# A change to a kernel

A Trainium2 kernel in Tile. Each change is traced through the code before it is run; then its result is given, and at the end why.

## The inputs

From the reference program:

~~~python
D_MODEL = 1024
BATCH = 1
SEQ = 1024
DEPTH = 2
PLE_DIM = 256
SB_HEADS = 8
SB_HEAD_DIM = 64
SB_WIDTH = SB_HEADS * SB_HEAD_DIM
RW_HEADS = 8
RW_HEAD_DIM = 64
RW_WIDTH = RW_HEADS * RW_HEAD_DIM
RW_DECAY_LORA = 64
RW_AAA_LORA = 64
RW_GATE_LORA = 160
RW_GN_EPS = 64e-5
RW_IN = 3 * RW_WIDTH + RW_DECAY_LORA + RW_AAA_LORA + RW_GATE_LORA
HYB_IN = 3 * SB_WIDTH + RW_IN
HYB_OUT = SB_WIDTH + RW_WIDTH
MLA_HEADS = 16
MLA_NOPE = 64
MLA_ROPE = 32
MLA_V = 64
MLA_Q_RANK = 384
MLA_KV_RANK = 256
MLA_DOWN = MLA_Q_RANK + MLA_KV_RANK + MLA_ROPE
ROPE_THETA = 10000.0
FFN_DIM = 2816
CONV_WIDTH = 3
Q_BLOCK = 128
NORM_EPS = 1e-6
N_EVEN = (DEPTH + 1) // 2
N_ODD = DEPTH // 2
kernel_name = "hybrid_sb_rwkv7_mla_convglu"
F32 = jnp.float32
~~~

The reference program's inputs, by name, type and shape:

~~~text
x: float32 [1, 1024, 1024]
p: float32 [2, 1, 1024, 256]
positions: int32 [1, 1024]
attn_norm: float32 [2, 1024]
ffn_norm: float32 [2, 1024]
ffn_w_in: float32 [2, 1024, 5632]
ffn_conv_w: float32 [2, 3, 2816]
ffn_conv_b: float32 [2, 2816]
ffn_w_out: float32 [2, 2816, 1024]
ple_w_proj: float32 [2, 256, 1024]
ple_norm: float32 [2, 1024]
ple_gate_norm: float32 [2, 1024]
ple_w_gate: float32 [2, 1024, 1024]
hyb_w_in: float32 [1, 1024, 3360]
hyb_w_out: float32 [1, 1024, 1024]
rw_mu: float32 [1, 1824]
rw_w0: float32 [1, 512]
rw_w2: float32 [1, 64, 512]
rw_a0: float32 [1, 512]
rw_a2: float32 [1, 64, 512]
rw_g2: float32 [1, 160, 512]
rw_k_k: float32 [1, 512]
rw_k_a: float32 [1, 512]
rw_r_k: float32 [1, 8, 64]
rw_ln_w: float32 [1, 512]
rw_ln_b: float32 [1, 512]
mla_w_down: float32 [1, 1024, 672]
mla_q_norm: float32 [1, 384]
mla_kv_norm: float32 [1, 256]
mla_w_uq: float32 [1, 384, 1536]
mla_w_ukv: float32 [1, 256, 2048]
mla_w_o: float32 [1, 1024, 1024]
final_norm: float32 [1024]
~~~

## The kernel

This version passes the check below. Parts that the changes do not touch are left out, as marked.

~~~python
from contextlib import ExitStack
import numpy as np
import concourse.bacc as bacc
import concourse.bass as bass
import concourse.tile as tile
from concourse import mybir
from concourse.bass_utils import run_bass_kernel_spmd
from concourse.masks import make_identity
F32 = mybir.dt.float32
R = mybir.dt.float32r
I32 = mybir.dt.int32
BF = mybir.dt.bfloat16
AF = mybir.ActivationFunctionType
OP = mybir.AluOpType
AX = mybir.AxisListType
PSUM = bass.MemoryType.PSUM
P = 128
S = 1024
D = 1024
KD = D // P
BW = 512
NBLK = S // BW
FFN = 2816
NFT = FFN // P
NORM_EPS = 1e-6
GN_EPS = 64e-5
HEADS = 8
PAIRS = HEADS // 2
CH = 64
NCH = S // CH
LEAD = 1.0
AHEAD = 2
WAIT = 6
SB_COST = PAIRS * KD * (KD + 1) // 2
DECAY_C = float(np.exp(-0.5))
MLA_H = 16
QR = 384
KVR = 256
ROPE_HALF = 16
MLA_SCALE = 1.0 / float(np.sqrt(96.0))
COLS = {}
def _col_layout():
    at = 0
    for name, n in (
        ("attn_norm0", 8), ("attn_norm1", 8), ("ffn_norm0", 8), ("ffn_norm1", 8),
        ("ple_norm0", 8), ("ple_norm1", 8), ("ple_gate_norm0", 8), ("ple_gate_norm1", 8),
        ("final_norm", 8),
        ("conv_b0", NFT), ("conv_b1", NFT),
        ("conv_w00", NFT), ("conv_w01", NFT), ("conv_w02", NFT),
        ("conv_w10", NFT), ("conv_w11", NFT), ("conv_w12", NFT),
        ("mu_r", 4), ("mu_k", 4), ("mu_v", 4), ("mu_l", 1), ("mu_g", 2),
        ("w0", 4), ("a0", 4), ("k_k", 4), ("k_a", 4), ("r_k", 4), ("ln_w", 8), ("ln_b", 4),
        ("q_norm", 3), ("kv_norm", 2), ("inv_freq", 1), ("rope_sign", 1),
    ):
        COLS[name] = (at, n)
        at += n
    return at
NCOLS = _col_layout()
class Trunk:
    def __init__(self, ctx, tc, t):
        self.ctx, self.tc, self.nc, self.t = ctx, tc, tc.nc, t
    def constants(self):
        nc, tc = self.nc, self.tc
        cp = self.ctx.enter_context(tc.tile_pool(name="const", bufs=1))
        self.cols = cp.tile([P, NCOLS], F32, name="cols")
        nc.sync.dma_start(out=self.cols, in_=self.t["cols"])
        self.ident = cp.tile([P, P], F32, name="ident")
        make_identity(nc, self.ident)
        self.ones = cp.tile([P, P], F32, name="ones")
        nc.vector.memset(self.ones, 1.0)
        self.eps = cp.tile([P, 2], F32, name="eps")
        nc.vector.memset(self.eps[:, 0:1], NORM_EPS)
        nc.vector.memset(self.eps[:, 1:2], GN_EPS)
        self.identb = cp.tile([P, P], BF, name="identb")
        nc.vector.tensor_copy(out=self.identb, in_=self.ident)
        self.causal, self.before = [cp.tile([P, P], BF, name=n) for n in ("causal", "before")]
        for m, sign, cmp in ((self.causal, 1, OP.is_ge), (self.before, -1, OP.is_gt)):
            nc.vector.memset(m, 0.0)
            nc.gpsimd.affine_select(out=m, in_=m, pattern=[[sign, P]], base=0, channel_multiplier=-sign, compare_op=cmp, fill=-1e30)
    def col(self, name, i=0):
        at, n = COLS[name]
        return self.cols[:, at + i:at + i + 1]
    def sumsq_step(self, pool, acc, src, first):
        nc = self.nc
        if first:
            nc.scalar.activation(out=acc, in_=src, func=AF.Square)
        else:
            sq = pool.tile([P, BW], F32, name="sq", bufs=2)
            nc.scalar.activation(out=sq, in_=src, func=AF.Square)
            nc.vector.tensor_tensor(out=acc, in0=acc, in1=sq, op=OP.add)
    def rms_from(self, pool, psum, acc, n, out):
        nc = self.nc
        ps = psum.tile([P, BW], F32, name="mm")
        nc.tensor.matmul(ps, lhsT=self.ones, rhs=acc, start=True, stop=True)
        sd = pool.tile([P, BW], F32, name="sd", bufs=1)
        nc.scalar.activation(out=sd, in_=ps, func=AF.Sqrt, scale=1.0 / n, bias=self.eps[:, 0:1])
        nc.vector.reciprocal(out=out, in_=sd)
    def split(self, hi, lo, src, eng=None):
        nc = self.nc
        nc.scalar.copy(out=hi, in_=src)
        (eng or nc.gpsimd).tensor_tensor(out=lo, in0=src, in1=hi, op=OP.subtract)
    def split_scaled(self, hi, lo, src, g):
        nc = self.nc
        nc.scalar.activation(out=hi, in_=src, func=AF.Copy, scale=g)
        nc.vector.scalar_tensor_tensor(out=lo, in0=src, scalar=g, in1=hi, op0=OP.mult, op1=OP.subtract)
    def weights(self, wp, src, kt, m, tag="", rawbufs=None, bufs=None):
        nc = self.nc
        raw = wp.tile([P, kt, m], F32, name="wraw" + tag, bufs=rawbufs or self.wbufs[0])
        nc.sync.dma_start(out=raw, in_=src)
        bufs = bufs or self.wbufs[1]
        hi = wp.tile([P, kt, m], R, name="whi" + tag, bufs=bufs)
        lo = wp.tile([P, kt, m], R, name="wlo" + tag, bufs=bufs)
        self.split(hi, lo, raw)
        return hi, lo
    def mm3(self, ps, terms, first=True, last=True):
        nc = self.nc
        seq = []
        for (wh, wl), (xh, xl) in terms:
            seq += [(wh, xh), (wh, xl), (wl, xh)]
        for i, (w, x) in enumerate(seq):
            nc.tensor.matmul(ps, lhsT=w, rhs=x, start=first and i == 0, stop=last and i == len(seq) - 1)
    def linears(self, wp, pm, xs, jobs, major=False, before=None):
        ws = []
        for src, kt, m, evac in jobs:
            kp = min(kt, 4)
            ws.append([(k, kp, self.weights(wp, src[:, k:k + kp], kp, m)) for k in range(0, kt, kp)])
        blocks = [[b] for b in range(NBLK)] if major or len(jobs) > 1 else [range(NBLK)]
        for bl in blocks:
            got = []
            for (src, kt, m, evac), pieces in zip(jobs, ws):
                ps = {b: pm.tile([P, BW], F32, name="mm") for b in bl}
                for i, (k0, kp, (wh, wl)) in enumerate(pieces):
                    for b in bl:
                        xh, xl = xs[b]
                        self.mm3(ps[b][:m], [((wh[:, k], wl[:, k]), (xh[:, k0 + k], xl[:, k0 + k])) for k in range(kp)],
                                 first=i == 0, last=i == len(pieces) - 1)
                got.append((evac, ps))
            for b in bl:
                if before:
                    before(b)
                for evac, ps in got:
                    evac(b, ps[b])
    def operand(self, pool):
        return [(pool.tile([P, KD, BW], R, name="xh", bufs=NBLK), pool.tile([P, KD, BW], R, name="xl", bufs=NBLK))
                for b in range(NBLK)]
    def norm_split(self, pool, psum, h, xs, gname, row):
        accs, rb = [], []
        for b, (xh, xl) in enumerate(xs):
# ... lines 149 to 151 left out
            acc = row.tile([P, BW], F32, name="row")
# ... lines 153 to 155 left out
        def rms(b):
            rb.append(row.tile([P, BW], F32, name="row"))
            self.rms_from(pool, psum, accs[b], D, rb[b])
        return rb, rms
    def open_tail(self, ctx):
        tc = self.tc
        self.wbufs = 3, 6
        self.xp = ctx.enter_context(tc.tile_pool(name="x", bufs=NBLK))
        self.wp = ctx.enter_context(tc.tile_pool(name="w", bufs=2))
        self.sp = ctx.enter_context(tc.tile_pool(name="s", bufs=2))
        self.row = ctx.enter_context(tc.tile_pool(name="row", bufs=6))
        self.pm = ctx.enter_context(tc.tile_pool(name="mm", bufs=8, space=PSUM))
    def block_tile(self, i, dtype=F32):
        return self.mp.tile([P, BW], dtype, name="mh" if i % 2 == 0 else "ml", bufs=8)
# ... lines 170 to 176 left out
        def job(f):
            def ev(b, ps):
                bs = slice(b * BW, (b + 1) * BW)
                nc.vector.tensor_tensor(out=h[:, f, bs], in0=h[:, f, bs], in1=ps, op=OP.add)
            return t[name][f], KD, P, ev
        self.in_groups(xs, [job(f) for f in range(KD)])
    def in_groups(self, xs, jobs, head=3, tail=3, before=None):
        n = len(jobs)
        cuts = [0, head] + list(range(head + 1, n - tail + 1)) + [n]
        for a, b in zip(cuts, cuts[1:]):
            if a < b:
                self.linears(self.wp, self.pm, xs, jobs[a:b], before=None if a else before)
    def conv_glu(self, h, layer):
# ... lines 190 to 195 left out
        def gate_up(i):
            gt = sp.tile([P, 2 + S], F32, name="gt")
# ... lines 198 to 200 left out
            def gate(b, ps):
                nc.vector.tensor_tensor(out=gt[:, 2 + b * BW:2 + (b + 1) * BW], in0=ps, in1=rb[b], op=OP.mult)
            def up(b, ps):
                o = b * BW
                u = sp.tile([P, BW], F32, name="u")
                nc.vector.tensor_tensor(out=u, in0=ps, in1=rb[b], op=OP.mult)
                c0 = sp.tile([P, BW], F32, name="c0")
# ... lines 208 to 217 left out
        for c in range(NFT // group):
# ... lines 219 to 232 left out
            for b in range(NBLK):
                bs = slice(b * BW, (b + 1) * BW)
                for f in range(KD):
                    ps = pm.tile([P, BW], F32, name="mm")
# ... lines 237 to 239 left out
    def ple(self, h, layer):
        nc, t = self.nc, self.t
        wp, sp, pm = self.wp, self.sp, self.pm
        ph = [sp.tile([P, S], R, name="ph", tag="gt") for k in range(2)]
        pl = [[sp.tile([P, BW], R, name="pl", tag=("u", "c0")[k]) for b in range(NBLK)] for k in range(2)]
        for b in range(NBLK):
            bs = slice(b * BW, (b + 1) * BW)
            for k in range(2):
                praw = wp.tile([P, BW], F32, name="praw", tag="wraw", bufs=self.wbufs[0])
# ... lines 249 to 251 left out
        eacc = [self.row.tile([P, BW], F32, name="row") for b in range(NBLK)]
        for f in range(KD):
            wh, wl = self.weights(wp, t["ple_w_proj"][layer, f], 2, P)
            for b in range(NBLK):
                bs = slice(b * BW, (b + 1) * BW)
                ps = pm.tile([P, BW], F32, name="mm")
# ... lines 258 to 263 left out
        def before(b):
            rms(b)
            eb.append(self.row.tile([P, BW], F32, name="row"))
            self.rms_from(sp, pm, eacc[b], D, eb[b])
        def job(f):
            def ev(b, ps):
                bs = slice(b * BW, (b + 1) * BW)
                g = sp.tile([P, BW], F32, name="g", tag="u")
                nc.vector.tensor_tensor(out=g, in0=ps, in1=rb[b], op=OP.mult)
                nc.scalar.activation(out=g, in_=g, func=AF.Sigmoid)
                nc.vector.scalar_tensor_tensor(out=e[f][b], in0=e[f][b], scalar=self.col(f"ple_norm{layer}", f),
                                               in1=eb[b], op0=OP.mult, op1=OP.mult)
                nc.vector.tensor_tensor(out=g, in0=g, in1=e[f][b], op=OP.mult)
                nc.vector.tensor_tensor(out=h[:, f, bs], in0=h[:, f, bs], in1=g, op=OP.add)
            return t["ple_w_gate"][layer, f], KD, P, ev
        self.in_groups(xs, [job(f) for f in range(KD)], before=before)
    def final(self, h, out):
        nc, sp = self.nc, self.sp
        for b in range(NBLK):
            bs = slice(b * BW, (b + 1) * BW)
            acc = self.row.tile([P, BW], F32, name="row")
            r = self.row.tile([P, BW], F32, name="row")
# ... lines 286 to 293 left out
    def rope_tables(self, sp, cosb, sinb, ssgn):
# ... lines 295 to 304 left out
        half_pi = sp.tile([P, 1], F32, name="half_pi", bufs=1)
        nc.vector.memset(half_pi, float(np.pi / 2))
        for b in range(NBLK):
            bs = slice(b * BW, (b + 1) * BW)
            pos = sp.tile([P, BW], I32, name="pos", tag="u")
            nc.sync.dma_start(out=pos, in_=t["positions"][0:1, bs].to_broadcast((P, BW)))
            ang = sp.tile([P, BW], F32, name="ang", tag="u")
            nc.vector.tensor_copy(out=ang, in_=pos)
            nc.vector.tensor_scalar(out=ang, in0=ang, scalar1=self.col("inv_freq"), scalar2=None, op0=OP.mult)
            k = sp.tile([P, BW], F32, name="turns", tag="c0")
# ... lines 315 to 324 left out
    def mla_front(self, ctx, h, close_h):
        nc, tc, t = self.nc, self.tc, self.t
        wp, sp, pm, row = self.wp, self.sp, self.pm, self.row
        cosb, sinb = [sp.tile([P, S], F32, name=n, tag="gt") for n in ("cosb", "sinb")]
# ... lines 329 to 333 left out
        cp = ctx.enter_context(tc.tile_pool(name="mla_c", bufs=1, side="right"))
        qn = [cp.tile([P, 3, S], R, name=f"qn{i}") for i in range(2)]
        kvn = [cp.tile([P, 2, S], R, name=f"kvn{i}") for i in range(2)]
        krope = cp.tile([P, S], R, name="krope")
        def down(c, accs, f, src):
            def ev(b, ps):
                nc.vector.tensor_tensor(out=c[f][b], in0=ps, in1=rb[b], op=OP.mult)
                self.sumsq_step(sp, accs[b], c[f][b], f == 0)
            return t["mla_w_down"][src], KD, P, ev
        lat = []
        for nt in (3, 2):
            lat.append(([[self.block_tile(b) for b in range(NBLK)] for f in range(nt)],
                        [row.tile([P, BW], F32, name="row") for b in range(NBLK)]))
        def rotated(b, ps):
            bs = slice(b * BW, (b + 1) * BW)
            kr = self.block_tile(b)
            nc.vector.tensor_tensor(out=kr[64:], in0=ps[64:], in1=rb[b][64:], op=OP.mult)
            t1 = sp.tile([P, BW], F32, name="t1", tag="u")
            t2 = sp.tile([P, BW], F32, name="t2", tag="c0")
            nc.vector.tensor_tensor(out=t1[64:96], in0=kr[64:96], in1=cosb[64:96, bs], op=OP.mult)
            nc.vector.tensor_tensor(out=t2[64:96], in0=kr[96:128], in1=ssgn[b][96:128], op=OP.mult)
            nc.vector.tensor_tensor(out=t1[64:96], in0=t1[64:96], in1=t2[64:96], op=OP.add)
            self.split(krope[64:96, bs], krope[96:128, bs], t1[64:96], eng=nc.vector)
# ... lines 357 to 359 left out
        for (c, accs), dst, gname in zip(lat, (qn, kvn), ("q_norm", "kv_norm")):
            nt = len(c)
            for b in range(NBLK):
                bs = slice(b * BW, (b + 1) * BW)
                r = row.tile([P, BW], F32, name="row")
# ... lines 365 to 370 left out
    def mla_rope(self, qn, cosb, sinb):
# ... lines 372 to 374 left out
        for g in range(2):
            ws = [self.weights(wp, t["mla_w_uq"][8 + 2 * g + j], 3, P) for j in range(2)]
            for b in range(NBLK):
                bs = slice(b * BW, (b + 1) * BW)
                pr = []
                for wh, wl in ws:
                    ps = pm.tile([P, BW], F32, name="mm")
                    self.mm3(ps, [((wh[:, k], wl[:, k]), (qn[0][:, k, bs], qn[1][:, k, bs])) for k in range(3)])
                    pr.append(ps)
                a = [sp.tile([P, BW], F32, name=f"ra{j}", tag=("u", "c0")[j % 2]) for j in range(4)]
# ... lines 385 to 397 left out
    def mla_attention(self, qn, kvn, krope, qrope):
        nc, tc, t = self.nc, self.tc, self.t
        with ExitStack() as ctx:
            cp = ctx.enter_context(tc.tile_pool(name="at_c", bufs=1))
            wp = ctx.enter_context(tc.tile_pool(name="at_w", bufs=2))
            sp = ctx.enter_context(tc.tile_pool(name="at_s", bufs=2))
            qp = ctx.enter_context(tc.tile_pool(name="at_q", bufs=4))
            vp = ctx.enter_context(tc.tile_pool(name="at_v", bufs=2))
            pm = ctx.enter_context(tc.tile_pool(name="at_p", bufs=3, space=PSUM))
            ps_ = ctx.enter_context(tc.tile_pool(name="at_ps", bufs=3, space=PSUM))
            po = ctx.enter_context(tc.tile_pool(name="at_po", bufs=2, space=PSUM))
            mask = cp.tile([P, BW], F32, name="mask")
# ... lines 410 to 412 left out
            kh = [cp.tile([P, S], R, name=f"kh{i}") for i in range(4)]
            kl = [cp.tile([P, S], R, name=f"kl{i}") for i in range(4)]
# ... lines 415 to 419 left out
            def prep(p):
                if p % 2 == 0:
                    v = vp.tile([P, KD, 4 * 64], F32, name="v")
                    wh, wl = self.weights(wp, t["mla_w_uv"][p // 2], 2, 256, tag="v", rawbufs=1, bufs=1)
                    for tt in range(KD):
                        ts = slice(tt * P, (tt + 1) * P)
                        ps = pm.tile([P, BW], F32, name="mm")
# ... lines 427 to 429 left out
                qh = [qp.tile([P, S], R, name="qh") for e in range(2)]
                ql = [qp.tile([P, S], R, name="ql") for e in range(2)]
# ... lines 432 to 435 left out
                for (w, kt, src, dh, dl) in ((t["mla_w_uk"][p], 2, kvn, [kh[i] for i in ki], [kl[i] for i in ki]),
                                             (t["mla_w_uq"][p], 3, qn, qh, ql)):
                    wh, wl = self.weights(wp, w, kt, P, tag="q", rawbufs=2, bufs=2)
                    for b in range(NBLK):
                        bs = slice(b * BW, (b + 1) * BW)
                        ps = pm.tile([P, BW], F32, name="mm")
# ... lines 442 to 446 left out
                for e in range(2):
                    mx = sp.tile([P, 8, 2], F32, name="mx")
                    nm = sp.tile([P, 8], F32, name="nm")
                    for i in range(8):
                        for c in range(i // 4 + 1):
                            n = BW if c < i // 4 else (i % 4 + 1) * P
                            ps = pm.tile([P, BW], F32, name="mm")
# ... lines 454 to 457 left out
                            else:
                                junk = sp.tile([P, BW], mybir.dt.bfloat16, name="junk", bufs=1)
# ... lines 460 to 463 left out
                    pt = pm.tile([P, BW], F32, name="mm")
                    nc.tensor.transpose(out=pt[:8, :P], in_=nm, identity=self.ident)
                    nmr = sp.tile([P, P], R, name="nmr")
# ... lines 467 to 469 left out
            def attend(p):
                qh, ql, ki = q[p]
                v = vg[p // 2]
                for b in range(NBLK):
                    nj = 4 * (b + 1)
                    op_ = po.tile([P, BW], F32, name="o")
                    acc = [sp.tile([P, BW], F32, name=f"acc{e}") for e in range(2)]
                    w0 = [None, None]
                    for j in range(nj):
# ... lines 479 to 483 left out
                        for e in range(2):
                            s = ps_.tile([P, BW], F32, name="s")
# ... lines 486 to 490 left out
                            w = sp.tile([P, BW], F32, name="w", bufs=6)
# ... lines 492 to 506 left out
                    den = pm.tile([P, BW], F32, name="mm")
                    for e in range(2):
                        nc.tensor.matmul(den[64 * e:64 * e + 64], lhsT=self.ones[:, :64], rhs=acc[e], start=True, stop=True)
                    rec = sp.tile([P, BW], F32, name="rec")
# ... lines 511 to 519 left out
    def hybrid_constants(self, ctx):
        nc, tc, t = self.nc, self.tc, self.t
        cp = ctx.enter_context(tc.tile_pool(name="hconst", bufs=1))
        self.hc = c = {}
        c["omu"] = cp.tile([P, 19], F32, name="omu")
# ... lines 525 to 528 left out
        c["block"] = cp.tile([P, P], F32, name="block")
# ... lines 530 to 532 left out
        for name, cmp in (("after", OP.is_gt), ("from", OP.is_ge)):
            c[name] = m = cp.tile([P, CH], F32, name=name)
# ... lines 535 to 538 left out
        c["rk"] = cp.tile([P, PAIRS, P], F32, name="rk")
        for p in range(PAIRS):
            nc.vector.tensor_scalar(out=c["rk"][:, p], in0=c["block"], scalar1=self.col("r_k", p), scalar2=None, op0=OP.mult)
        c["egc"] = cp.tile([P, NCH, PAIRS], F32, name="egc")
# ... lines 543 to 547 left out
    def hybrid(self, h, close_h, open_blocks):
        with ExitStack() as ctx:
            self.hybrid_constants(ctx)
            self.hybrid_in(h, close_h)
            open_blocks()
            o = [[self.block_tile(b) for b in range(NBLK)] for k in range(KD)]
            self.hybrid_mix(o)
        return o
    def hybrid_in(self, h, close_h):
        nc, tc, t, hc, hd = self.nc, self.tc, self.t, self.hc, self.hd
        with ExitStack() as ctx:
            xp = ctx.enter_context(tc.tile_pool(name="hy_x", bufs=1))
            wp = ctx.enter_context(tc.tile_pool(name="hy_w", bufs=2))
            sp = ctx.enter_context(tc.tile_pool(name="hy_s", bufs=1))
            pm = ctx.enter_context(tc.tile_pool(name="hy_p", bufs=4, space=PSUM))
            pk = ctx.enter_context(tc.tile_pool(name="hy_pk", bufs=1, space=PSUM))
            pa = ctx.enter_context(tc.tile_pool(name="hy_pa", bufs=2, space=PSUM))
            row = ctx.enter_context(tc.tile_pool(name="hy_row", bufs=4))
            self.wbufs = 2, 3
            xs = self.operand(xp)
            lora = xp.tile([P, S], F32, name="lora")
            rb, rms = self.norm_split(sp, pm, h, xs, "attn_norm0", row)
            close_h()
            hc["keep"] = xp.tile([P, BW // CH, CH], F32, name="keep")
            nc.vector.memset(hc["keep"], 1.0)
            nc.vector.memset(hc["keep"][:, :, 0:1], 0.0)
            hc["wa"] = xp.tile([P, 512], F32, name="wa")
            nc.sync.dma_start(out=hc["wa"], in_=t["rw_wa"])
            tp = ctx.enter_context(tc.tile_pool(name="hy_t", bufs=1, side="right"))
            def mixed(src, m, mu, omu, done, first=False):
                pf = sp.tile([P, 1 + S], F32, name="pf", bufs=1)
                nc.vector.memset(pf[:m, 0:1], 0.0)
                def ev(b, ps):
                    o = b * BW
                    nc.vector.tensor_tensor(out=pf[:m, 1 + o:1 + o + BW], in0=ps[:m], in1=rb[b][:m], op=OP.mult)
                    part = sp.tile([P, BW], F32, name="part", tag="sq", bufs=2)
                    nc.scalar.activation(out=part[:m], in_=pf[:m, 1 + o:1 + o + BW], func=AF.Copy, scale=omu[:m])
                    out = done(b)
                    nc.vector.scalar_tensor_tensor(out=out[:m], in0=pf[:m, o:o + BW], scalar=mu[:m], in1=part[:m],
                                                   op0=OP.mult, op1=OP.add)
                self.linears(wp, pm, xs, [(src, KD, m, ev)], first, before=rms if first else None)
            mixed(t["hyb_w_in"][0], P, self.col("mu_l"), hc["omu"][:, 12:13], lambda b: lora[:, b * BW:(b + 1) * BW], first=True)
            nc.scalar.activation(out=lora[0:64], in_=lora[0:64], func=AF.Tanh)
            def rwkv(p):
                tiles = {}
                for j, (name, off) in enumerate((("r", 0), ("k", 4), ("v", 8))):
                    got = []
                    def done(b):
                        got.append(tp.tile([P, BW], F32, name="x" + name, bufs=2 if name == "v" else 4))
                        return got[-1]
                    mixed(t["hyb_w_in"][1 + 3 * p + j], P, self.col("mu_" + name, p), hc["omu"][:, off + p:off + p + 1], done)
                    tiles[name] = got
                for b in range(NBLK):
                    self.rwkv_prepare(tp, pk, pa, lora, p, b, tiles["v"][b], tiles["r"][b], tiles["k"][b])
            def gate_in():
                got = [[], []]
                for j, m in enumerate((P, 32)):
                    w = t["hyb_w_in"][1 + 3 * PAIRS] if m == P else t["hyb_w_gl"]
                    def done(b):
                        got[j].append(tp.tile([P, BW], F32, name="xg", tag="xr", bufs=4))
                        return got[j][-1]
                    mixed(w, m, self.col("mu_g", j), hc["omu"][:, 13 + j:14 + j], done)
                raw, gh, gl, raw1 = [tp.tile([P, 512], F32 if n[0] == "r" else R, name="g2" + n, tag="xk", bufs=4)
# ... lines 611 to 615 left out
                gs = tp.tile([P, 512], R, name="g2s", tag="xv", bufs=2)
                nc.scalar.copy(out=gs[:96], in_=raw1[:96])
                nc.vector.tensor_tensor(out=gs[32:64], in0=raw1[32:64], in1=gs[32:64], op=OP.subtract)
                for b in range(NBLK):
# ... lines 620 to 622 left out
                    xh, xl = [tp.tile([P, BW], R, name="sg" + n, tag="sg", bufs=2) for n in "hl"]
                    xs1 = tp.tile([P, BW], R, name="sgs", tag="a", bufs=2)
# ... lines 625 to 628 left out
                    for p in range(PAIRS):
                        cols = slice(p * P, (p + 1) * P)
                        ps = pa.tile([P, BW], F32, name="aux")
                        self.mm3(ps, [((gh[:, cols], gl[:, cols]), (xh, xl))], last=False)
                        nc.tensor.matmul(ps, lhsT=gs[:96, cols], rhs=xs1[:96], start=False, stop=True)
                        out = tp.tile([P, BW], F32, name="gate", tag="em", bufs=2)
                        nc.scalar.copy(out=out, in_=ps)
                        nc.sync.dma_start(out=hd["gate"][p, :, b * BW:(b + 1) * BW], in_=out)
            def stick(p):
                for j, name in enumerate(("sq", "sk", "sv")):
                    def ev(b, ps):
                        bs = slice(b * BW, (b + 1) * BW)
                        st = tp.tile([P, BW], F32, name="st", bufs=2)
                        nc.vector.scalar_tensor_tensor(out=st, in0=ps, scalar=0.125 if name == "sq" else 1.0, in1=rb[b],
                                                       op0=OP.mult, op1=OP.mult)
                        if name == "sv":
                            tr = pa.tile([P, BW], F32, name="aux")
                            for i in range(4):
                                nc.tensor.transpose(out=tr[:, i * P:(i + 1) * P], in_=st[:, i * P:(i + 1) * P], identity=self.ident)
                            st = tp.tile([P, BW], F32, name="stv", tag="vs", bufs=2)
                            nc.scalar.copy(out=st, in_=tr)
                            nc.sync.dma_start(out=hd[name][p, :, bs], in_=st)
                        else:
                            hl = [tp.tile([P, BW], R, name="st" + x) for x in "hl"]
# ... lines 653 to 669 left out
    def rwkv_prepare(self, tp, pk, pa, lora, p, b, v, r, k):
        nc, hc, hd = self.nc, self.hc, self.hd
        bs = slice(b * BW, (b + 1) * BW)
        n = BW // CH
        ch = lambda x: x.rearrange("p (c t) -> p c t", t=CH)
        cols = slice(p * P, (p + 1) * P)
        def temp(name, shape=None, bufs=1):
            return tp.tile(shape or [P, BW], F32, name=name, bufs=bufs)
        tr = pa.tile([P, BW], F32, name="aux")
# ... lines 679 to 688 left out
        for i, (dst, bias) in enumerate(((sg, "w0"), (a, "a0"))):
            rows = slice(64 * i, 64 * i + 64)
            ps = pa.tile([P, BW], F32, name="aux")
# ... lines 692 to 698 left out
        nc.vector.memset(ep[:, :, 0:1], 1.0)
        nc.scalar.activation(out=ep[:, :, 1:], in_=ch(gs), func=AF.Exp, scale=-DECAY_C)
        nc.scalar.activation(out=em, in_=gs, func=AF.Exp, scale=DECAY_C)
        nc.vector.tensor_copy(out=hc["egc"][:, b * n:(b + 1) * n, p], in_=ep[:, :, CH])
# ... lines 703 to 706 left out
        ps = pa.tile([P, BW], F32, name="aux")
        nc.tensor.matmul(ps, lhsT=hc["block"], rhs=sq, start=True, stop=True)
        nc.vector.tensor_scalar(out=sq, in0=ps, scalar1=1e-24, scalar2=None, op0=OP.max)
        nc.vector.reciprocal(out=sq, in_=sq)
        nc.vector.scalar_tensor_tensor(out=sq, in0=k, scalar=kk, in1=sq, op0=OP.mult, op1=OP.mult)
        nc.vector.tensor_tensor(out=ch(ar[:, 0]), in0=ch(sq), in1=ep[:, :, 0:CH], op=OP.mult)
        nc.vector.tensor_tensor(out=ch(ar[:, 1]), in0=ch(r), in1=ep[:, :, 1:], op=OP.mult)
        nc.vector.scalar_tensor_tensor(out=sg, in0=k, scalar=kk, in1=a, op0=OP.mult, op1=OP.mult)
        for e, rows in enumerate((slice(0, 64), slice(64, 128))):
            nc.gpsimd.tensor_tensor(out=bk[rows, :, 2 * e], in0=ch(sg)[rows], in1=ch(em)[rows], op=OP.mult)
        kn = temp("kn")
        nc.scalar.activation(out=kn, in_=a, func=AF.Identity, scale=self.col("k_a", p), bias=hc["omu"][:, 15 + p:16 + p])
        nc.vector.tensor_tensor(out=kn, in0=kn, in1=k, op=OP.mult)
        nc.gpsimd.tensor_tensor(out=bk[:, :, 1], in0=ch(kn), in1=ch(em), op=OP.mult)
        nc.vector.tensor_tensor(out=kn, in0=kn, in1=r, op=OP.mult)
        ps = pa.tile([P, BW], F32, name="aux")
        nc.tensor.matmul(ps, lhsT=hc["rk"][:, p], rhs=kn, start=True, stop=True)
        bv = tp.tile([P, BW], F32, name="bv", tag="sq")
# ... lines 725 to 732 left out
        for e in range(2):
            rows = slice(64 * e, 64 * e + 64)
            ps = pa.tile([P, BW], F32, name="aux")
            for c in range(n):
                nc.tensor.transpose(out=ps[:, c * CH:(c + 1) * CH], in_=bk[rows, c, e:e + 2].rearrange("p a t -> p (a t)"),
                                    identity=self.ident[rows, rows])
            (nc.vector.tensor_copy if e else nc.scalar.copy)(out=bks[:, e], in_=ch(ps))
            nc.sync.dma_start(out=hd["bk"][p, e, :, bs], in_=bks[:, e].rearrange("p c t -> p (c t)"))
        for c0 in range(0, n, 4):
# ... lines 742 to 745 left out
            for e in range(2):
                rows, other = slice(64 * e, 64 * e + 64), slice(64 - 64 * e, 128 - 64 * e)
                ps = pk.tile([P, 4, P], F32, name=f"pk{e}")
# ... lines 749 to 759 left out
    def rwkv_invert(self, tp, g):
        nc, hd = self.nc, self.hd
        H = CH // 2
        la = tp.tile([P, H, H], F32, name="la")
        x = tp.tile([P, H, H], F32, name="xinv")
# ... lines 765 to 773 left out
        for s in range(H - 1):
            m, w = H - 1 - s, s + 1
            tmp = tp.tile([P, H * H // 4], F32, name="itmp", bufs=2)
            prod = tmp[:, :m * w].rearrange("p (a b) -> p a b", b=w)
            nc.vector.tensor_tensor(out=prod, in0=la[:, s, s + 1:].unsqueeze(2).to_broadcast((P, m, w)),
                                    in1=x[:, s:s + 1, 0:w].to_broadcast((P, m, w)), op=OP.mult)
            nc.vector.tensor_tensor(out=x[:, s + 1:, 0:w], in0=x[:, s + 1:, 0:w], in1=prod, op=OP.subtract)
        xt = tp.tile([P, H, H], F32, name="xinvt", tag="la")
        nc.vector.tensor_copy(out=xt, in_=x.rearrange("p a b -> p b a"))
        xd = self.tc.dram_tile([2, P, H * H], F32, name=f"xinv{g}")
        for i, src in enumerate((x, xt)):
            nc.sync.dma_start(out=xd[i], in_=src.rearrange("p a b -> p (a b)"))
        return xd
    def rwkv_merge(self, tp, pa, g, xd):
        nc, hd = self.nc, self.hd
        H = CH // 2
        for p in range(2):
            full = tp.tile([P, NCH, CH], F32, name="xfull")
            a21 = tp.tile([P, NCH, H], F32, name="a21")
            x1 = tp.tile([P, NCH, H], F32, name="x1")
            px = tp.tile([P, NCH, H], F32, name="px")
            for e in range(2):
                row = 64 * e
                nc.gpsimd.memset(full[row + H:row + 2 * H, :, 0:H], 0.0)
                nc.sync.dma_start(out=a21[row:row + H], in_=hd["at"][2 * g + p, row:row + H].rearrange("s (c t) -> s c t", t=CH)[:, :, H:])
                for b in range(2):
                    lane = ((p * 2 + e) * 2 + b) * NCH
                    part = xd[:, lane:lane + NCH].rearrange("i c (s t) -> i s c t", t=H)
                    nc.sync.dma_start(out=full[row + H * b:row + H * b + H, :, H * b:H * b + H], in_=part[1])
                    if b == 0:
                        nc.sync.dma_start(out=x1[row:row + H], in_=part[0])
            for e in range(2):
                top, bot = slice(64 * e, 64 * e + H), slice(64 * e + H, 64 * e + 2 * H)
                ps = pa.tile([P, NCH, H], F32, name="aux")
                for c in range(NCH):
                    nc.tensor.matmul(ps[bot, c], lhsT=a21[top, c], rhs=x1[top, c], start=True, stop=True)
                nc.scalar.copy(out=px[bot], in_=ps[bot])
                ps = pa.tile([P, NCH, H], F32, name="aux")
                for c in range(NCH):
                    nc.tensor.matmul(ps[top, c], lhsT=px[bot, c], rhs=full[bot, c, H:], start=True, stop=True)
                nc.scalar.activation(out=full[top, :, H:], in_=ps[top], func=AF.Copy, scale=-1.0)
            nc.sync.dma_start(out=hd["xt"][2 * g + p], in_=full.rearrange("p c t -> p (c t)"))
    def hybrid_mix(self, o):
        tc = self.tc
        with ExitStack() as ctx:
            rp = ctx.enter_context(tc.tile_pool(name="rw_p", bufs=1))
            pc = ctx.enter_context(tc.tile_pool(name="rw_ps", bufs=1, space=PSUM))
            pz = ctx.enter_context(tc.tile_pool(name="mix_z", bufs=2, space=PSUM))
            pw = ctx.enter_context(tc.tile_pool(name="mix_w", bufs=2, space=PSUM))
            y = rp.tile([P, NCH, PAIRS, 64], F32, name="y")
            chain = self.rwkv_chain(ctx, pc, y)
            first, second = self.stick_breaking(ctx, pz, pw, o)
            finish = self.rwkv_out(ctx, pw, y, o)
            units = [(p, i, e) for p in range(PAIRS) for i in range(KD) for e in range(2)]
            total = sum(i + 1 for _, i, _ in units)
            done, steps, due = 0, 0, []
            for n, unit in enumerate(units):
                if n == 0:
                    for u in units[:AHEAD]:
                        first(*u)
                if n + AHEAD < len(units):
                    first(*units[n + AHEAD])
                done += unit[1] + 1
                while steps < 3 * NCH and steps * total * LEAD < done * 3 * NCH:
                    next(chain)
                    steps += 1
                    if steps % (3 * NCH // NBLK) == 0:
                        next(finish)
                        due.append(n + WAIT)
                second(*unit)
                if due and n >= due[0]:
                    next(finish)
                    due.pop(0)
            for _ in finish:
                pass
    def rwkv_chain(self, ctx, pp, y):
        nc, tc, hc, hd = self.nc, self.tc, self.hc, self.hd
        W = 2
        wp = ctx.enter_context(tc.tile_pool(name="rc_w", bufs=2))
        sp = ctx.enter_context(tc.tile_pool(name="rc_s", bufs=2))
        zp = ctx.enter_context(tc.tile_pool(name="rc_z", bufs=1))
        rho = [zp.tile([P, 2, PAIRS, W, CH], F32, name=f"rho{i}") for i in range(2)]
        xbd = [zp.tile([P, PAIRS, W, P], F32, name=f"xbd{i}") for i in range(2)]
        for z in rho + xbd:
            nc.gpsimd.memset(z, 0.0)
        halves = even, odd = slice(0, 64), slice(64, 128)
        def stacks(c):
            st = sp.tile([P, 2, 2, PAIRS, 64], F32, name="stacks", bufs=3)
            for e, rows in enumerate((odd, even)):
                src = hd["vr"][:, rows, c * CH:(c + 1) * CH].rearrange("q p i -> p q i")
                for j in range(2):
                    nc.sync.dma_start(out=st[rows, j, e], in_=src)
            return st[:, 0], st[:, 1]
        def window(c):
            ts = slice(c * CH, (c + W) * CH)
            i = (c // W) % 2
            rv, qq, bk = [wp.tile([P, 2, PAIRS, W, CH], F32, name=n) for n in ("rv", "qq", "bk")]
            for dst, n in ((rv, "rv"), (bk, "bk"), (qq, "qq")):
                for e in range(2):
                    nc.sync.dma_start(out=dst[:, e], in_=hd[n][:, e, :, ts].rearrange("q p (c t) -> p q c t", t=CH))
            for e, rows in enumerate(halves):
                nc.sync.dma_start(out=rho[i][rows, e], in_=hd["rho"][:, rows, ts].rearrange("q p (c t) -> p q c t", t=CH))
                for d in range(W):
                    nc.sync.dma_start(out=xbd[i][rows, :, d, rows],
                                      in_=hd["xt"][:, rows, (c + d) * CH:(c + d + 1) * CH].rearrange("q p t -> p q t"))
            return rv, qq, bk, rho[i], xbd[i]
        sv, uv = stacks(0)
        ahead = window(0)
        nc.vector.memset(sv[even, 0], 0.0)
        nc.vector.memset(sv[odd, 1], 0.0)
        for c in range(NCH):
            w = c % W
            if w == 0:
                rv, qq, bk, rh, xb = ahead
                if c + W < NCH:
                    ahead = window(c + W)
            ps = pp.tile([P, PAIRS, 64], F32, name="ch", bufs=2)
            for p in range(PAIRS):
                for e in range(2):
                    nc.tensor.matmul(ps[halves[e], p], lhsT=rv[:, e, p, w], rhs=sv[:, e, p], start=True, stop=True)
            rs = sp.tile([P, PAIRS, 64], F32, name="rs")
            nc.scalar.activation(out=rs, in_=ps, func=AF.Copy, scale=-1.0)
            yield
            ps = pp.tile([P, PAIRS, 64], F32, name="ch", bufs=2)
            for p in range(PAIRS):
                nc.tensor.matmul(ps[:, p], lhsT=xb[:, p, w], rhs=rs[:, p], start=True, stop=True)
            nc.scalar.copy(out=uv[even, 0], in_=ps[even])
            nc.scalar.copy(out=uv[odd, 1], in_=ps[odd])
            yield
            if c + 1 < NCH:
                nsv, nuv = stacks(c + 1)
                ps = pp.tile([P, PAIRS, 64], F32, name="ch", bufs=2)
                for p in range(PAIRS):
                    for e in range(2):
                        nc.tensor.matmul(ps[halves[e], p], lhsT=bk[:, e, p, w], rhs=uv[:, e, p], start=True, stop=True)
                for e, rows in enumerate(halves):
                    nc.vector.tensor_tensor(out=nsv[rows, e], in0=ps[rows], in1=sv[rows, e], op=OP.add)
                    nc.vector.tensor_tensor(out=nsv[rows, e], in0=nsv[rows, e],
                                            in1=hc["egc"][rows, c].unsqueeze(2).to_broadcast((64, PAIRS, 64)), op=OP.mult)
            py = pp.tile([P, PAIRS, 64], F32, name="py", bufs=1)
            for p in range(PAIRS):
                for e in range(2):
                    out = py[halves[1 - e], p]
                    nc.tensor.matmul(out, lhsT=rh[:, e, p, w], rhs=sv[:, e, p], start=True, stop=False)
                    nc.tensor.matmul(out, lhsT=qq[:, e, p, w], rhs=uv[:, e, p], start=False, stop=True)
            nc.scalar.copy(out=y[:, c], in_=py)
            if c + 1 < NCH:
                sv, uv = nsv, nuv
            yield
    def rwkv_out(self, ctx, pw, y, o):
        nc, tc, t, hc, hd = self.nc, self.tc, self.t, self.hc, self.hd
        sp = ctx.enter_context(tc.tile_pool(name="ro_s", bufs=1))
        G, n = 4, BW // CH
        bc = lambda x: x.unsqueeze(3).to_broadcast((P, G, PAIRS, 64))
        for b in range(NBLK):
            bs = slice(b * BW, (b + 1) * BW)
            groups = [slice(c, c + G) for c in range(b * n, (b + 1) * n, G)]
            def load(p):
                got = []
                for name in ("bv", "gate"):
                    got.append(sp.tile([P, BW], F32, name=name, bufs=2))
                    nc.sync.dma_start(out=got[-1], in_=hd[name][p, :, bs])
                return got
            ahead = [load(p) for p in range(2)]
            stat = sp.tile([P, 2, NCH, PAIRS], F32, name="stat")
            mean, var = stat[:, 0], stat[:, 1]
            for cs in groups:
                nc.vector.tensor_reduce(out=mean[:, cs], in_=y[:, cs], axis=AX.X, op=OP.add)
                nc.vector.tensor_scalar(out=mean[:, cs], in0=mean[:, cs], scalar1=1.0 / 64, scalar2=None, op0=OP.mult)
                nc.vector.tensor_tensor(out=y[:, cs], in0=y[:, cs], in1=bc(mean[:, cs]), op=OP.subtract)
                for c in range(cs.start, cs.stop, 2):
                    sq = sp.tile([P, 2, PAIRS, 64], F32, name="gsq")
                    nc.scalar.activation(out=sq, in_=y[:, c:c + 2], func=AF.Square)
                    nc.vector.tensor_reduce(out=var[:, c:c + 2], in_=sq, axis=AX.X, op=OP.add)
            vs = var[:, b * n:(b + 1) * n]
            nc.scalar.activation(out=vs, in_=vs, func=AF.Sqrt, scale=1.0 / 64, bias=self.eps[:, 1:2])
            nc.vector.reciprocal(out=vs, in_=vs)
            for cs in groups:
                nc.vector.tensor_tensor(out=y[:, cs], in0=y[:, cs], in1=bc(var[:, cs]), op=OP.mult)
            yield
            for p in range(PAIRS):
                bv, gate = ahead[p]
                out = o[PAIRS + p][b]
                for cs in groups:
                    at = slice((cs.start - b * n) * CH, (cs.stop - b * n) * CH)
                    ps = pw.tile([P, G, P], F32, name="tr")
                    for i in range(G):
                        nc.tensor.transpose(out=ps[0:64, i], in_=y[:, cs.start + i, p], identity=self.ident)
                    for e, rows in enumerate((slice(0, 64), slice(64, 128))):
                        view = lambda x: x[rows, at].rearrange("p (c t) -> p c t", t=CH)
                        nc.vector.scalar_tensor_tensor(out=view(out), in0=ps[0:64, :, 64 - 64 * e:128 - 64 * e],
                                                       scalar=self.col("ln_w", 2 * p + e)[0:64], in1=view(bv),
                                                       op0=OP.mult, op1=OP.add)
                nc.gpsimd.tensor_tensor(out=out, in0=out, in1=gate, op=OP.mult)
                if p + 2 < PAIRS:
                    ahead.append(load(p + 2))
            yield
    def stick_breaking(self, ctx, pz, pw, o):
        nc, tc, hd = self.nc, self.tc, self.hd
        sp = ctx.enter_context(tc.tile_pool(name="sb_s", bufs=2))
        po = ctx.enter_context(tc.tile_pool(name="sb_o", bufs=1, space=PSUM))
        zero = sp.tile([P, 1], F32, name="zero", bufs=1)
        nc.gpsimd.memset(zero, 0.0)
        def load(p):
            v = sp.tile([P, KD, P], F32, name="v")
            nc.sync.dma_start(out=v, in_=hd["sv"][p].rearrange("s (c x) -> s c x", x=P))
            sets = []
            for e in range(2):
                rows = slice(64 * e, 64 * e + 64)
                q, kh, kl = [sp.tile([P, S], R, name=n, bufs=3) for n in ("q", "kh", "kl")]
                for i, half in enumerate((slice(0, 64), slice(64, 128))):
                    nc.sync.dma_start(out=q[half].bitcast(F32), in_=hd["sq"][p, i, rows])
                    nc.sync.dma_start(out=kh[half].bitcast(F32), in_=hd["sk"][p, 0, rows])
                    nc.sync.dma_start(out=kl[half].bitcast(F32), in_=hd["sk"][p, 1, rows])
                sets.append((q, kh, kl))
            return v, sets
        pairs = [load(0)]
        weights, outs = {}, {}
        def first(p, i, e):
            if (i, e) == (2, 0) and p + 1 < PAIRS:
                pairs.append(load(p + 1))
            q, kh, kl = pairs[p][1][e]
            ts = slice(i * P, (i + 1) * P)
            n = (i + 1) * P
            stay = sp.tile([P, S + 1], F32, name="stay", bufs=4)
            take = sp.tile([P, S], F32, name="take", bufs=4)
            nc.vector.memset(stay[:, n:n + 1], 1.0)
            for c in range(0, n, BW):
                m = min(BW, n - c)
                z = pz.tile([P, BW], F32, name="z")
                nc.tensor.matmul(z[:, :m], lhsT=q[:, ts], rhs=kh[:, c:c + m], start=True, stop=False)
                if c + m == n:
                    nc.tensor.matmul(z[:, m - P:m], lhsT=self.identb, rhs=self.before, start=False, stop=False)
                nc.tensor.matmul(z[:, :m], lhsT=q[:, ts], rhs=kl[:, c:c + m], start=False, stop=True)
                nc.scalar.activation(out=stay[:, c:c + m], in_=z[:, :m], func=AF.Sigmoid, scale=-1.0)
                nc.scalar.activation(out=take[:, c:c + m], in_=z[:, :m], func=AF.Sigmoid)
            nc.vector.tensor_tensor_scan(out=stay[:, 0:n][:, ::-1], data0=stay[:, 0:n][:, ::-1], data1=zero.to_broadcast((P, n)),
                                         initial=1.0, op0=OP.mult, op1=OP.add)
            nc.vector.tensor_tensor(out=take[:, :n], in0=take[:, :n], in1=stay[:, 1:n + 1], op=OP.mult)
            weights[p, i, e] = take
        def second(p, i, e):
            take = weights.pop((p, i, e))
            w = sp.tile([P, KD, P], F32, name=f"wt{e}", bufs=1)
            for c in range(0, i + 1, 4):
                m = min(4, i + 1 - c)
                tr = pw.tile([P, 4, P], F32, name="tr")
                for j in range(m):
                    nc.tensor.transpose(out=tr[:, j], in_=take[:, (c + j) * P:(c + j + 1) * P], identity=self.ident)
                nc.scalar.copy(out=w[:, c:c + m], in_=tr[:, :m])
            outs[e] = w
            if e:
                v = pairs[p][0]
                out = po.tile([P, P], F32, name="o")
                for j in range(i + 1):
                    for h in range(2):
                        nc.tensor.matmul(out[64 * h:64 * h + 64], lhsT=v[:, j, 64 * h:64 * h + 64], rhs=outs[h][:, j],
                                         start=j == 0, stop=j == i)
                nc.vector.tensor_copy(out=o[p][i // 4][:, i % 4 * P:i % 4 * P + P], in_=out)
        return first, second
    def pool_tile(self, ctx, name, side):
        pool = ctx.enter_context(self.tc.tile_pool(name=name, bufs=1, side=side))
        return pool.tile([P, KD, S], F32, name=name)
    def open_blocks(self):
        self.mp = self.ctx.enter_context(self.tc.tile_pool(name="blocks", bufs=8, side="right"))
    def run(self):
        nc, t = self.nc, self.t
        self.constants()
        def load(src):
            def into(h):
                for b in range(NBLK):
                    bs = slice(b * BW, (b + 1) * BW)
                    for k in range(KD):
                        nc.sync.dma_start(out=h[:, k, bs], in_=src[:, k, bs])
            return into
        with ExitStack() as c_x:
            x = self.pool_tile(c_x, "x", "right")
            load(t["x"])(x)
            o = self.hybrid(x, c_x.close, self.open_blocks)
        with ExitStack() as c_mla:
            with ExitStack() as c_h, ExitStack() as c_tail:
                h = self.pool_tile(c_h, "h", "right")
                self.open_tail(c_tail)
                self.out_proj("hyb_w_out", o, load(t["x"]), h)
                self.conv_glu(h, 0)
                self.ple(h, 0)
                hd = self.tc.dram_tile([P, KD, S], F32, name="hd")
                for b in range(NBLK):
                    bs = slice(b * BW, (b + 1) * BW)
                    for k in range(KD):
                        nc.sync.dma_start(out=hd[:, k, bs], in_=h[:, k, bs])
                front = self.mla_front(c_mla, h, c_h.close)
            o = self.mla_attention(*front)
        h = self.pool_tile(self.ctx, "h1", "right")
        self.open_tail(self.ctx)
        self.out_proj("mla_w_o", o, load(hd), h)
        self.conv_glu(h, 1)
        self.ple(h, 1)
        self.final(h, t["out"])
INPUTS = ("x", "p", "positions", "cols", "ffn_w_in", "ffn_w_out", "ple_w_proj", "ple_w_gate", "hyb_w_in", "hyb_w_gl", "hyb_w_out",
          "rw_wa", "rw_g2", "mla_w_down", "mla_w_uq", "mla_w_uk", "mla_w_uv", "mla_w_o")
def _blocks(w, cols=P):
    k, m = w.shape
    return np.ascontiguousarray(w.reshape(k // P, P, m // cols, cols).transpose(2, 1, 0, 3))
def _feat(v):
    return v.reshape(-1, P).T
def layout(inputs):
    g = {k: np.asarray(v) for k, v in inputs.items()}
    a = {}
    a["x"] = np.ascontiguousarray(g["x"][0].T.reshape(KD, P, S).transpose(1, 0, 2))
    a["p"] = np.ascontiguousarray(g["p"][:, 0].transpose(0, 2, 1).reshape(2, 2, P, S).transpose(0, 2, 1, 3))
    a["ffn_w_in"] = np.stack([_blocks(w) for w in g["ffn_w_in"]])
    a["ffn_w_out"] = g["ffn_w_out"]
    a["ple_w_proj"] = np.stack([_blocks(w) for w in g["ple_w_proj"]])
    a["ple_w_gate"] = np.stack([_blocks(w) for w in g["ple_w_gate"]])
    cols = np.zeros((P, NCOLS), np.float32)
    def put(name, v):
        at, n = COLS[name]
        cols[:, at:at + n] = _feat(v)
# ... lines 1092 to 1126 left out
    put("inv_freq", np.tile(inv, P // ROPE_HALF))
    put("rope_sign", np.tile(np.repeat(np.float32([-1.0, 1.0]), ROPE_HALF), P // 32))
# ... lines 1129 to 1142 left out
def kernel(**inputs):
    arrays = layout(inputs)
    nc = bacc.Bacc("TRN2", target_bir_lowering=False, num_devices=1)
    t = {n: nc.dram_tensor(f"in_{n}", arrays[n].shape, mybir.dt.from_np(arrays[n].dtype), kind="ExternalInput").ap() for n in INPUTS}
    t["out"] = nc.dram_tensor("out_0", (P, KD, S), F32, kind="ExternalOutput").ap()
    with tile.TileContext(nc) as tc, ExitStack() as ctx:
        Trunk(ctx, tc, t).run()
    r = run_bass_kernel_spmd(nc, [{f"in_{n}": arrays[n] for n in INPUTS}], core_ids=[0])
    out = r.results[0]["out_0"]
    return np.ascontiguousarray(out.transpose(1, 0, 2).reshape(D, S).T)[None]
~~~

## The check

Each version is built for the chip and then run in the instruction-level simulator with its race detector on. The run must end, and the outputs must be finite and agree with the reference within bounds. A version can fail by a data race, a semaphore race, a deadlock, NaN or inf, wrong values, a read of memory that it has not written, or a refusal by the build. The simulator fills memory that was never written with NaN and refuses most reads of bytes that still belong to an earlier tile. Tile gives a tile its slot at its first write; tiles of one tag take their slots in the order in which the code first writes them, while other ready work may be reordered; a deadlock over slots is found when the kernel is built.

## Change 1, to the kernel above

~~~diff
--- before.py
+++ after.py
@@ -28,9 +28,9 @@
 PAIRS = HEADS // 2
 CH = 64
 NCH = S // CH
-LEAD = 1.0
+LEAD = 1.05
 AHEAD = 2
-WAIT = 6
+WAIT = 5
 SB_COST = PAIRS * KD * (KD + 1) // 2
 DECAY_C = float(np.exp(-0.5))
 MLA_H = 16
~~~

### Trace

1. The diff has one hunk with two constants.
 - `LEAD` 1.0 to 1.05: used in the `while` condition of `hybrid_mix`. It decides when, and how often, `next(chain)` runs, so it touches the tile `y` (pool `rw_p`), the PSUM tags `ch` and `py`, and the first call on `finish` for each block.
 - `WAIT` 6 to 5: used in `due.append(n + WAIT)`. It decides at which unit the second half of a `finish` block is emitted, touching `bv`, `gate`, the PSUM tag `tr` and the `o` tiles.

2. Trip counts. `units` has 4 x 8 x 2 = 64 entries. `total = sum(i + 1 ...)` is 36 x 2 x 4 = 288. `3 * NCH` is 48, since `NCH` is 1024/64 = 16. The condition `steps * total * LEAD < done * 3 * NCH` becomes steps x 6.3 < done after division by 48; before the change it was steps x 6 < done.

3. First trips of the new loop. At n = 0, `done` = 1: 0 < 1 runs step 1; then 6.3 < 1 fails. At n = 1, `done` = 2, nothing. Units 2 and 3 bring `done` to 4 and 6, nothing. Unit 4 (i = 2) gives 9: 6.3 < 9 runs step 2; 12.6 < 9 fails. Each `next(chain)` still emits its sections in order.

4. Middle trip. After two pairs (n = 31) `done` = 144: step index 22 needs 138.6 < 144, giving `steps` = 23; index 23 needs 144.9 < 144, false. At n = 32, `done` = 145: 144.9 < 145 holds, `steps` = 24, and 24 % 24 == 0. Then `next(finish)` runs the block 0 statistics over chunks 0 to 7, and `due` gets 32 + 5 = 37. Does chunk 7 exist by then? Each chunk takes three yields, and the third is preceded by `nc.scalar.copy(out=y[:, c], in_=py)`; 24 steps cover chunks 0 to 7. That read is covered.

5. `WAIT` = 5: at n = 37, `next(finish)` emits the block 0 transposes and writes `o[PAIRS + p][0]`. Could this claim a block slot too early? Tags `mh` and `ml` have `bufs=8`, and `o` asks for 8 tiles of each (`KD` = 8 per parity of b). All 16 have their own slot, so the order of first writes among them cannot starve anything. The `tr` tiles are each evacuated right after their transposes, in both `second` and `rwkv_out`. The shift by one unit closes here.

6. Last trip. At n = 63, `done` = 288. Index 44 needs 277.2 < 288 and index 45 needs 283.5 < 288, so `steps` reaches 46. Index 46 needs 289.8 < 288, which is false. With the old constant, index 47 needed 282 < 288 and all 48 steps ran. Now the loop ends with `steps` = 46.

7. Does anything else drain `chain`? After the loop only `for _ in finish: pass` appears; nothing advances `chain`. Steps 1 to 45 are chunks 0 to 14 entire; step 46 is the first section of chunk 15, ending after `rs`. The two missing sections hold the `uv` copies and `nc.scalar.copy(out=y[:, c], in_=py)` for c = 15. The generator is left suspended, so those instructions are never created.

8. Who reads chunk 15? `steps` never reaches 48, so block 1 statistics are not called within the loop, but `for _ in finish` runs them. There `groups` for b = 1 is slices 8:12 and 12:16. `nc.vector.tensor_reduce(out=mean[:, cs], in_=y[:, cs], ...)` with 12:16 reads `y[:, 15]`, 256 floats per partition. Is there another writer of these bytes before it? The in-place subtract and multiply on `y` come later and read it too; no memset of `y` appears in `hybrid_mix`, `rwkv_chain` or `rwkv_out`. So these bytes are read with no write under `y`.

9. What is in those bytes? `y` is 16 x 4 x 64 x 4 = 16 KiB per partition, in a left-side pool opened after `hybrid_in` released its pools, such as `hy_x`, whose operand tiles are 16 KiB each. The space plausibly belongs to an earlier tile; otherwise it is unwritten. Either way the read itself is at fault before arithmetic results matter. A reordering cannot help, since no writer exists.

10. Remaining places: the unfinished chunk leaves `rs` unread and the last `uv` half unwritten, with no reader emitted for either. No wait depends on an absent instruction, so no hang follows.

11. Weighing. The certain fault on every schedule is the statistics read of `y[:, 12:16]` with chunk 15 never written. `WAIT` is harmless. Refusal of the read comes first where earlier tile data lies. The forecast is a failure by a read of memory not written under `y`.

Verdict before the run: it reads memory that it has not written, or goes out of bounds (chance of passing: 2 in 100).

### Result

The version read memory that it had not written, or went out of bounds.

~~~text
RuntimeError: Attempt to read data for sbuf tensor y_4030 (id: 601) accessed memory that's potentially conflicting with
  - xh_161 (line 144, 
~~~

## Trying a fix

Steps 6 to 8 found this: `y_4030` is the tile `y`, whose chunk 15 is never written, and `xh_161` is an earlier `operand` tile; the message is cut after line 144. The repair must drain `chain` before `finish`, whatever value `LEAD` has.

~~~diff
--- before.py
+++ after.py
@@ -845,4 +845,6 @@
                     next(finish)
                     due.pop(0)
+            for _ in chain:
+                pass
             for _ in finish:
                 pass
~~~

The loop leaves `steps` at 46; the drain emits the two missing sections of chunk 15, so `y[:, 15]` is written before `finish` resumes with the statistics of block 1. The extra `next` only ends the generator. No slot is added, and `ch` and `py` keep their order and their evacuations. What remains is a small risk of a second fault in the shifted order of units around `WAIT`. Chance of passing: 95 in 100.

The patched version passed the check.

The run confirms that draining `chain` before `finish` cures the fault, with `LEAD` 1.05 and `WAIT` 5 both kept; nothing was run on a chip. It does not test either constant alone. The patch gives up placing the last two chain sections among the units: they come after the last `second`. "The repair must drain `chain`" is too strong: a `LEAD` below 288 / 282, about 1.021, also lets all 48 steps run.

## Why change 1 failed

The deciding rule comes from the code: index 47, the last, must pass the `while` condition by the last unit, where `done` is 288. With `LEAD` 1.0 it needed 282, so the pacing test alone ran the chain out, and no drain was there to back it up.

A chip would be harmed too: the last two sections of chunk 15 do not exist in the program, so `y` there is stale data.

The trace in hindsight. Step 6 decided it, with the recount of the last trip, and that count holds. Step 8 then found the reader in the drained `finish`. Step 9 left open whether the bytes were blank or an earlier tile's; the message settles it as an operand tile, by the code in `hy_x`, the pool that step 9 named. Step 5 holds `WAIT` = 5 harmless, and the patched version passed with it. No verdict step rests on left-out lines.

To carry over. When a pacing factor decides how many times a generator is advanced, compute the step count after the last trip. If it falls short of the full count and later code reads what the last steps write, check that something drains the generator before that code.
